# A change to a kernel

A Trainium2 kernel in Tile. Each change is traced through the code before it is run; then its result is given, and at the end why.

## The inputs

From the reference program:

~~~python
D_MODEL = 1024
BATCH = 1
SEQ = 512
DEPTH = 2
EPS = 1e-6
ROPE_THETA = 500000.0
Q_BLOCK = 128
D_FF = 2816
NEG_BIG = -1e30
FORCE_SCORE = 1e9
A_HEADS = 6
A_Q_RANK = 192
A_KV_RANK = 128
A_NOPE = 64
A_ROPE = 32
A_V = 64
B_HEADS = 6
B_KV_GROUPS = 2
B_HPG = B_HEADS // B_KV_GROUPS
B_DH = 64
B_ROT = B_DH // 4
CMP_LEN = 32
CMP_STRIDE = 16
SLC_LEN = 64
SLC_TOPN = 16
WINDOW = 512
C_HEADS = 4
C_DH = 32
C_ROT = C_DH // 4
MIX_WIDTH = A_HEADS * A_V + B_HEADS * B_DH + C_HEADS * 2 * C_DH
A_COLS = A_Q_RANK + A_KV_RANK + A_ROPE
B_COLS = B_HEADS * B_DH + 6 * B_KV_GROUPS * B_DH + 3 * B_HEADS
C_COLS = 3 * C_HEADS * 2 * C_DH
IN_COLS = A_COLS + B_COLS + C_COLS
kernel_name = 'hybrid_mla_nsa_diffattn_macaron'
~~~

The reference program's inputs, by name, type and shape:

~~~text
x: float32 [1, 512, 1024]
positions: int32 [1, 512]
ffn1_norm: float32 [2, 1024]
ffn1_wg: float32 [2, 1024, 2816]
ffn1_wu: float32 [2, 1024, 2816]
ffn1_wd: float32 [2, 2816, 1024]
mix_norm: float32 [2, 1024]
w_in: float32 [2, 1024, 2290]
mla_q_norm: float32 [2, 192]
mla_kv_norm: float32 [2, 128]
mla_w_uq: float32 [2, 192, 576]
mla_w_ukv: float32 [2, 128, 768]
nsa_pe_k: float32 [2, 32, 64]
nsa_pe_v: float32 [2, 32, 64]
nsa_phi_k1: float32 [2, 2048, 64]
nsa_phi_k2: float32 [2, 64, 64]
nsa_phi_v1: float32 [2, 2048, 64]
nsa_phi_v2: float32 [2, 64, 64]
diff_lq1: float32 [2, 32]
diff_lk1: float32 [2, 32]
diff_lq2: float32 [2, 32]
diff_lk2: float32 [2, 32]
diff_sub_norm: float32 [2, 64]
w_out: float32 [2, 1024, 1024]
ffn2_norm: float32 [2, 1024]
ffn2_wg: float32 [2, 1024, 2816]
ffn2_wu: float32 [2, 1024, 2816]
ffn2_wd: float32 [2, 2816, 1024]
final_norm: float32 [1024]
~~~

## The kernel

This version passes the check below. Parts that the changes do not touch are left out, as marked.

~~~python
import math
from itertools import islice
from contextlib import ExitStack
import concourse.bass as bass
import concourse.tile as tile
from concourse import mybir
from concourse._compat import with_exitstack
F32 = mybir.dt.float32
F32R = mybir.dt.float32r
BF16 = mybir.dt.bfloat16
I32 = mybir.dt.int32
AF = mybir.ActivationFunctionType
ALU = mybir.AluOpType
AX = mybir.AxisListType
P = 128
T = 512
NT = T // P
D = 1024
KD = D // P
DFF = 2816
KF = DFF // P
L = 2
EPS = 1e-6
NB = 16
WPAD = 2 * (T + 32)
A_SCALE = 96.0 ** -0.5
B_SCALE = 64.0 ** -0.5
C_SCALE = 32.0 ** -0.5
INV_A = [float.fromhex(v) for v in (
    "0x1.0000000000000p+0", "0x1.c2ef780000000p-2", "0x1.8d27600000000p-3", "0x1.5dc95a0000000p-4",
    "0x1.3411900000000p-5", "0x1.0f53860000000p-6", "0x1.ddee9e0000000p-8", "0x1.a4ee400000000p-9",
    "0x1.72ba420000000p-10", "0x1.46831a0000000p-11", "0x1.1f91f00000000p-12", "0x1.fa8b860000000p-14",
    "0x1.be21880000000p-15", "0x1.88ec200000000p-16", "0x1.5a0f4e0000000p-17", "0x1.30c94e0000000p-18")]
INV_B = [float.fromhex(v) for v in (
    "0x1.0000000000000p+0", "0x1.8d27600000000p-3", "0x1.3411900000000p-5", "0x1.ddee9e0000000p-8",
    "0x1.72ba420000000p-10", "0x1.1f91f00000000p-12", "0x1.be21880000000p-15", "0x1.5a0f4e0000000p-17")]
INV_C = [float.fromhex(v) for v in (
    "0x1.0000000000000p+0", "0x1.3411900000000p-5", "0x1.72ba420000000p-10", "0x1.be21880000000p-15")]
T_POS = [(0, 0), (1, 0), (2, 0), (1, 384)]
C_ID, C_ONE, C_BLK, C_MSK, C_CM, C_C01, C_FRQ, C_SGN, C_END = 0, 128, 256, 384, 512, 640, 768, 771, 774
PLAN = [
    ("c0", "", "f.f..fb.f..f.b.bf..bb...", "p2 p0 cl1 cl2"),
    ("c1", "c0", "f.f..b..ff.f..fbb..bb...", "lat p1 b8 cl3 an"),
    ("c2", "c1", "ff....fbf..f.bb..f.bb...", "t9 ak0 av0"),
    ("c3", "c2", "ff...f.bf.f..bbf..bb...", "b4 aq0 cn0 aq1 b5 b3"),
    ("a0", "c3", "f.bf..b.b.fb...b.", "av1"),
    ("a1", "a0", "f..bbf...bf..b.b..", "aq2 ak1 cn1 phk aq3"),
    ("a2", "a1", "f.b.fb...fb.b..b", "b6"),
    ("a3", "a2", "f...bf.b.f.b.b..b.", "fk aq4 ak2 aq5 phv bq0 bq1 b7 bq2 fv bk00"),
    ("a4", "a3", "f.fb..bfb.b.b..", "v24 v24 kv bk10"),
    ("a5", "a4", "f.bf..bb.fb....b..", "v16 pc v32 vx out"),
    ("b00", "a5", "f..bf...bf.b...b.b.", "o8 pt"),
    ("b01", "b00", "f..bf..bf.b..b..b.", "o8"),
    ("b10", "b01", "f..bf...bf.b...b.b.", "o8"),
    ("b11", "b10", "f..bf...bf.b...b.b.", "o8"),
    ("b20", "b11", "f..bf...bf.b...b.b.", "o8"),
    ("b21", "b20", "f..bf...bf.b...b.b.", "bk01 bk11 o8"),
    ("b30", "b21", "f..bf...bf.b...b.b.", "o8"),
    ("b31", "b30", "f.bf....bfb....b.b.", "o10"),
    ("b40", "b31", "f..bf...bf...bb..b.", "o6"),
    ("b41", "b40", "f..bf...bfb....b.b.", "o8"),
    ("b50", "b41", "f.bfb...fb...b.b.", "o4"),
    ("b51", "b50", "f..fb...bf.b...b.b.", "o12"),
    ("", "b51", "f.bf..b.fb..b.b.", "o8"),
]
SPARE = ('an', 'h6', 'h9', 'ho3', 'ho4', 'hq0', 'hq1', 'hq2', 'hq3', 'w0', 'w2', 'w3', 'w7')
NROW = 2
@with_exitstack
def tile_hybrid_trunk(ctx: ExitStack, tc: tile.TileContext, I, out, dbg=None):
    nc = tc.nc
    pe, ve, sc, gp, sy = nc.tensor, nc.vector, nc.scalar, nc.gpsimd, nc.sync
    cp = ctx.enter_context(tc.tile_pool(name="cp", bufs=1))
    wp = ctx.enter_context(tc.tile_pool(name="wp", bufs=1))
    bp = ctx.enter_context(tc.tile_pool(name="bp", bufs=1))
    tp = ctx.enter_context(tc.tile_pool(name="tp", bufs=1))
    sp = ctx.enter_context(tc.tile_pool(name="sp", bufs=1))
    pp = ctx.enter_context(tc.tile_pool(name="pp", bufs=1, space=bass.MemoryType.PSUM))
    dp = ctx.enter_context(tc.tile_pool(name="dp", bufs=1, space=bass.MemoryType.DRAM))
    uid = [0]
    def nm(s):
        uid[0] += 1
        return f"{s}_{uid[0]}"
    BANKS = {"m": 3, "s": 2, "t": 2, "o": 1}
    ALL = "mstmstmo"
    turn = [0]
    def psum(tags, shape=(P, T)):
        turn[0] += 1
        tag = tags[turn[0] % len(tags)]
        return pp.tile(list(shape), F32, tag=tag, name=nm("ps" + tag), bufs=BANKS[tag])
    def btile(dt=F32R, shape=(P, 2, T)):
        return bp.tile(list(shape), dt, tag="b", name=nm("b"), bufs=NB)
    PAIRS = {"qk": 8, "pt": 4}
    def pair(tag, dt=F32R):
        return bp.tile([P, 2, T], dt, tag=tag, name=nm(tag), bufs=PAIRS[tag])
    def tmp(dt=F32, shape=(P, T)):
        return tp.tile(list(shape), dt, tag="t", name=nm("t"), bufs=6)
    def wide():
        return tp.tile([P, 1280], F32, tag="pn", name=nm("pn"), bufs=4)
    def two():
        w = wide()
        return w[:, 0:T], w[:, T:2 * T]
    def loaded(src):
        t = tp.tile([P, T], F32, tag="xin", name=nm("xin"), bufs=2)
        sy.dma_start(t, src)
        return t
    def small(shape, tag, dt=F32, bufs=2):
        return sp.tile(list(shape), dt, tag=tag, name=nm(tag), bufs=bufs)
    def f32(ap):
        return ap.bitcast(F32) if ap.dtype == F32R else ap
    def split(src, hi, lo, scale=None, eng=ve):
        high = sc.copy(hi, src) if scale is None else sc.mul(hi, src, scale)
        if scale is None:
            eng.tensor_tensor(lo, src, f32(hi), op=ALU.subtract)
        else:
            eng.scalar_tensor_tensor(lo, src, scale, f32(hi), op0=ALU.mult, op1=ALU.subtract)
        return high
    def weight_tiles():
        return (wp.tile([P, 8 * P], F32, tag="raw", name=nm("raw"), bufs=3),
                wp.tile([P, 2, WPAD], F32R, tag="whl", name=nm("whl"), bufs=3))
    def weights(src, rows=P, cols=8 * P, eng=gp):
        raw, hl = weight_tiles()
        sy.dma_start(raw[:rows, :cols], src)
        split(raw[:rows, :cols], hl[:rows, 0, :cols], hl[:rows, 1, :cols], eng=eng)
        return hl
    def move(dst, src):
        return sy.dma_start(f32(dst), f32(src))
    PASS = ((0, 0), (0, 1), (1, 0))
    def mm3(ps, pairs, first=True, last=True):
        n = len(pairs)
        for k, (w, x) in enumerate(pairs):
            for j, (a, b) in enumerate(PASS):
                pe.matmul(ps, w(a), x(b), start=first and k == 0 and j == 0, stop=last and k == n - 1 and j == 2)
    def rsqrt_slow(ps, mul, r):
        ms, y = tmp(), tmp()
        sc.activation(y, ps, AF.Ln, bias=epst, scale=mul)
        sc.activation(ms, ps, AF.Identity, bias=epst, scale=mul)
        sc.activation(y, y, AF.Exp, scale=-0.5)
        gp.tensor_tensor(r, y, y, op=ALU.mult)
        gp.tensor_tensor(r, r, ms, op=ALU.mult)
        sc.activation(r, r, AF.Identity, bias=halft, scale=-0.5)
        gp.tensor_tensor(r, r, y, op=ALU.mult)
        return r
    def rsqrt(ps, mul, r):
        n = ps.shape[1]
        ms, y = tmp()[:, :n], tmp()[:, :n]
        sc.activation(y, ps, AF.Ln, bias=epst, scale=mul)
        ve.tensor_scalar(ms, ps, mul, EPS, op0=ALU.mult, op1=ALU.add)
        sc.activation(y, y, AF.Exp, scale=-0.5)
        ve.scalar_tensor_tensor(r, y, -0.5, y, op0=ALU.mult, op1=ALU.mult)
        ve.tensor_tensor(r, r, ms, op=ALU.mult)
        ve.scalar_tensor_tensor(r, r, 1.5, y, op0=ALU.add, op1=ALU.mult)
        return r
    sc.preload_act_table_set("natural_log_exp_and_others")
    gains = cp.tile([P, 3 * L + 1, KD], F32, name="gains")
    sy.dma_start(gains, I["gains"])
    x0 = [t[:, j] for t in [btile(F32) for _ in range(KD // 2)] for j in range(2)]
    w0 = [weight_tiles() for _ in range(2)]
    H = 4 * P
    for p in range(2):
        for m in range(4 * p, 4 * p + 4):
            sy.dma_start(x0[m], I["xT"][:, m])
            if m % 4 == 0:
                for j in range(2):
                    sy.dma_start(w0[j][0][:, p * H:(p + 1) * H], I["ffn1_gu"][0, 0, j, :, p * H:(p + 1) * H])
    zero = cp.tile([P, T], BF16, name="zero")
    gp.memset(zero, 0.0)
    pz = psum("m")
    for _ in range(10):
        pe.matmul(pz, zero[:, :P], zero, start=True, stop=True)
    cst = cp.tile([P, C_END], F32, name="cst")
    sy.dma_start(cst, I["consts"])
    ident = cst[:, C_ID:C_ID + P]
    ones = cst[:, C_ONE:C_ONE + P]
# ... lines 174 to 176 left out
    idb = cp.tile([P, P], BF16, name="idb")
    mskb = cp.tile([P, 2 * P], BF16, name="mskb")
# ... lines 179 to 181 left out
    epst = cp.tile([P, 1], F32, name="epst")
    gp.memset(epst, EPS)
    halft = cp.tile([P, 1], F32, name="halft")
    gp.memset(halft, 1.5)
    xs = [I["xT"]]
    POOLED = (1, 3, 6)
    class Normed:
        def __init__(self, gi, final=False):
            self.gi, self.final, self.hl, self.acc = gi, final, [], None
            if xs[-1] is not I["xT"] or gi:
                xs.append(dp.tile([P, KD, T], F32, name=nm("xs")))
            self.keep = xs[-1]
        def take(self, m, x, eng=sc):
            if self.keep is not I["xT"] and not self.final:
                sy.dma_start(self.keep[:, m], x)
            if not self.final:
                t = btile()
                self.high = split(x, t[:, 0], t[:, 1], gains[:, self.gi, m:m + 1])
                self.hl.append(t)
            sq = tmp()
            if eng is sc:
                sc.activation(sq, x, AF.Square)
                if self.final and m in POOLED:
                    gp.tensor_scalar(x, x, gains[:, self.gi, m:m + 1], None, op0=ALU.mult)
            else:
                eng.tensor_tensor(sq, x, x, op=ALU.mult)
            if self.acc is not None:
                gp.tensor_tensor(sq, sq, self.acc, op=ALU.add)
            self.acc = sq
        def place(self, m):
            if not self.final:
                return tmp()
            if m % 2 == 0:
                self.pair = btile(F32)
            self.hl.append(self.pair[:, m % 2])
            return self.hl[-1]
        def begin(self, part):
            self.sum = psum(ALL)[:, part]
            pe.matmul(self.sum, ones, self.acc[:, part], start=True, stop=False)
        def end(self, x, part):
            n = part.stop - part.start
            sq = tmp()[:, part]
            sc.activation(sq, x[:, part], AF.Square)
            pe.matmul(self.sum, ones, sq, start=False, stop=True)
            rs = rsqrt(self.sum, 1.0 / D, small([P, T], "rstd")[:, part])
            for m in range(0, KD, 2):
                o = wide()[:, :2 * n].rearrange("p (m t) -> p m t", m=2)
                for j in range(2):
                    if m + j in POOLED:
                        gp.tensor_tensor(o[:, j], self.hl[m + j][:, part], rs, op=ALU.mult)
                    else:
                        ve.scalar_tensor_tensor(o[:, j], self.hl[m + j][:, part], gains[:, self.gi, m + j:m + j + 1], rs, op0=ALU.mult, op1=ALU.mult)
                sy.dma_start(out[:, m:m + 2, part], o)
        def total(self, product, tags="o"):
            self.sum = psum(tags)
            product(self.sum, ones, self.acc, start=True, stop=True)
    tabs = dp.tile([3, 2, P, T], F32, name="tabs")
    def rotary():
        pos_i = tmp(I32)
        sy.dma_start(pos_i, I["positions"].broadcast_to([P, T]))
        pos = tmp()
        ve.tensor_copy(pos, pos_i)
        c1 = 6.28125
        c2 = float.fromhex("0x1.fb4p-10")
        c3 = 2 * math.pi - c1 - c2
        for g in range(3):
            n, r = two()
            ve.tensor_scalar(r, pos, cst[:, C_FRQ + g:C_FRQ + g + 1], None, op0=ALU.mult)
            ve.tensor_scalar(n, r, 1.0 / (2 * math.pi), 12582912.0, op0=ALU.mult, op1=ALU.add)
            ve.tensor_scalar(n, n, -12582912.0, None, op0=ALU.add)
            for c in (c1, c2, c3):
                ve.scalar_tensor_tensor(r, n, -c, r, op0=ALU.mult, op1=ALU.add)
            ve.tensor_scalar(r, r, 3.1415925, -3.1415925, op0=ALU.min, op1=ALU.max)
            s, h = two()
            sc.activation(s, r, AF.Sin)
            sc.activation(h, r, AF.Sin, scale=0.5)
            ve.tensor_scalar(s, s, cst[:, C_SGN + g:C_SGN + g + 1], None, op0=ALU.mult)
            ve.tensor_tensor(h, h, h, op=ALU.mult)
            ve.tensor_scalar(h, h, -2.0, 1.0, op0=ALU.mult, op1=ALU.add)
            sy.dma_start(tabs[g, 0], h)
            sy.dma_start(tabs[g, 1], s)
    last_silu = [None]
    def ffn(l, xn, wgu, wd, nxt, hook=None, begin=None):
        rs = None
        hs = []
        for f in range(KF):
            if f == 4 and hook:
                hook()
            pss = []
            for j in range(2):
                if f == 0 and begin:
                    pss = begin(xn, psum(ALL), psum(ALL))
                    break
                w = weights(wgu[l, f, j], eng=ve)
                pj = psum(ALL)
                mm3(pj, [((lambda a, k=k: w[:, a, k * P:(k + 1) * P]), (lambda b, k=k: xn.hl[k][:, b])) for k in range(KD)])
                pss.append(pj)
            if rs is None:
                xn.total(pe.matmul, ALL)
                rs = rsqrt(xn.sum, 1.0 / D, small([P, T], "rstd"))
            g, u = two()
            ve.tensor_tensor(g, pss[0], rs, op=ALU.mult)
            last_silu[0] = sc.activation(g, g, AF.Silu)
            ve.tensor_tensor(u, pss[1], rs, op=ALU.mult)
            gp.tensor_tensor(u, u, g, op=ALU.mult)
            ht = pair("qk") if f < 8 else pair("pt") if f < 12 else btile()
            split(u, ht[:, 0], ht[:, 1])
            hs.append(ht)
        if nxt.final:
            with tc.issue_after(last_silu[0].ins):
                sc.preload_act_table_set("natural_log_exp_and_others")
        for m in range(KD):
            x = loaded(xn.keep[:, m])
            xo = nxt.place(m)
            ends = nxt.final and m == KD - 1
            ws = []
            for part in (slice(0, T // 2), slice(T // 2, T)) if ends else (slice(0, T),):
                py = psum(ALL)[:, part]
                for c0 in range(0, KF, 8):
                    n = min(8, KF - c0)
                    if c0 // 8 == len(ws):
                        ws.append(weights(wd[l, m, :, c0 * P:(c0 + n) * P], cols=n * P, eng=ve))
                    w = ws[c0 // 8]
                    mm3(py, [((lambda a, k=k: w[:, a, k * P:(k + 1) * P]),
                              (lambda b, k=k: hs[c0 + k][:, b, part])) for k in range(n)],
                        first=c0 == 0, last=c0 + n == KF)
                if ends:
                    nxt.begin(part)
                ve.scalar_tensor_tensor(xo[:, part], py, 0.5, x[:, part], op0=ALU.mult, op1=ALU.add)
                if ends:
                    nxt.end(xo, part)
            if not ends:
                nxt.take(m, xo)
    def begin(xn, *pss):
        for k in range(KD):
            xn.take(k, x0[k], gp)
            for j in range(2):
                raw, hl = w0[j]
                if k % 4 == 0:
                    c = slice(k * P, k * P + H)
                    with tc.issue_after(xn.high.ins):
                        split(raw[:, c], hl[:, 0, c], hl[:, 1, c])
                mm3(pss[j], [((lambda a: hl[:, a, k * P:(k + 1) * P]), (lambda b: xn.hl[k][:, b]))], k == 0, k == KD - 1)
        return pss
    SWAP16 = [(i + 16) % 32 for i in range(32)]
    SWAP8 = [i + 8 if i < 8 else i - 8 if i < 16 else i for i in range(32)]
    SWAP4 = [i + 4 if i < 4 else i - 4 if i < 8 else i for i in range(32)]
    def rope(src, cos, sin, swap, r0=0, r1=P, eng=gp):
        t, sw = tmp()[r0:r1], tmp()[r0:r1]
        ve.stream_shuffle(sw, src, swap)
        ve.tensor_tensor(t, src, cos[r0:r1], op=ALU.mult)
        eng.tensor_tensor(sw, sw, sin[r0:r1], op=ALU.mult)
        eng.tensor_tensor(t, t, sw, op=ALU.add)
        return t
    def tables(g, by):
        t = btile(F32)
        for j in range(2):
            gp.tensor_tensor(t[:, j], loaded(tabs[g, j]), by, op=ALU.mult)
        return t[:, 0], t[:, 1]
    def mm(*args, **kw):
        return tc.keep_in_program_order(pe.matmul(*args, **kw))
    def mm3y(ps, pairs):
        n = len(pairs)
        for k, (w, x) in enumerate(pairs):
            for j, (a, b) in enumerate(PASS):
                mm(ps, w(a), x(b), start=k == j == 0, stop=k == n - 1 and j == 2)
                yield
    def turn_tile(dst, src, idn):
        return tc.keep_in_program_order(pe.transpose(dst, src, idn))
    def scores(passes, out):
        w = wide()
        pn = [w[:, 0:128], w[:, 128:384], w[:, 384:768], w[:, 768:1280]]
        sm = small([P, NT], "sm", bufs=4)
        for tiles in ((1, 0), (2,), (3,)):
            bank = psum("s")
            m = P * len(tiles)
            part, c = {}, 0
            for i in tiles:
                n = (i + 1) * P
                part[i] = bank[:, c:c + n]
                for j, (q, k) in enumerate(passes):
                    mm(part[i], q[:, i * P:n], k[:, :n], start=i == tiles[0] and j == 0, stop=False, skip_group_check=True)
                c += n
            d = tiles[0] * P
            mm(bank[:, d:d + m], idb, mskb[:, :m], start=False, stop=True, skip_group_check=True)
            for i in tiles:
                nmx = small([P, 1], "nmx", bufs=8)
                ve.reduce_max(nmx, part[i], axis=AX.X, negate=True)
                sc.activation(pn[i], part[i], AF.Exp, bias=nmx, accum_out=sm[:, i:i + 1])
            if tiles[0] == NT - 1:
                out += [pn, sm]
            yield
    def turned(pn, pt):
        for b in range(3):
            bank = psum("t")
            for j in range(NT):
                bb, c = T_POS[j]
# ... lines 379 to 384 left out
            t = pair("pt") if b < 2 else tp.tile([P, 2, 2 * P], F32R, tag="pt2", name=nm("pt2"), bufs=2)
            split(bank[:, :n], t[:, 0, :n], t[:, 1, :n])
            pt.append(t)
            yield
    def weigh(po, pt, v, first, last):
        for j in range(NT):
            b, c = T_POS[j]
            ph, pl = (pt[b][:, k, c:c + T - j * P] for k in range(2))
            mm(po[:, j * P:], v[:, j], ph, start=first and j == 0, stop=False, skip_group_check=True)
            mm(po[:64, j * P:], v[:, j, 0:64], pl, start=False, stop=last and j == NT - 1, skip_group_check=True)
            if j == 0:
                yield
        yield
    def fold(po, dst):
        sc.copy(dst, po[64:128])
        ve.tensor_tensor(dst, po[0:64], dst, op=ALU.add)
    def scale_rows(pn, f):
        for i in range(NT):
            if i < NROW:
                sc.mul(pn[i], pn[i], f[:, i:i + 1])
            else:
                ve.tensor_scalar(pn[i], pn[i], f[:, i:i + 1], None, op0=ALU.mult)
# ... lines 407 to 410 left out
        def work(upto):
            nonlocal done
            while queue and (done < upto or queue[0][1] == 0):
                if next(queue[0][0], queue) is queue:
                    queue.pop(0)
                else:
                    done += queue[0][1]
# ... lines 418 to 432 left out
    def mix(l, xn, nxt):
# ... lines 434 to 436 left out
        rs = []
        S = {}
        ot = [None] * 8
        def norm():
            xn.total(mm)
            with tc.issue_after(table_set.ins):
                rs.append(rsqrt(xn.sum, 1.0 / D, small([P, T], "rstd")))
        def norm_token():
            ps = psum("t")
            for i in range(NT):
                turn_tile(ps[:, i * 32:(i + 1) * 32], rs[0][:32, i * P:(i + 1) * P], ident[:32, :32])
            rn = small([P, NT], "rn")
            ve.tensor_copy(rn, ps[:, :P].rearrange("p (i c) -> p i c", i=NT)[:, :, 0])
            rs.append(rn)
        def project(c, done, eng=gp):
            w = weights(I["w_in"][l, c], eng=ve if "w%d" % c in SPARE else eng)
            pj = psum("m")
            yield from mm3y(pj, [((lambda a, k=k: w[:, a, k * P:(k + 1) * P]), (lambda b, k=k: xg[k][:, b])) for k in range(KD)])
            done(pj)
        def project2(c0, c1):
            cs = []
            for c in (c0, c1):
# ... lines 459 to 470 left out
        def scaled(pj, by):
            t = tmp()
            ve.tensor_tensor(t, pj, by, op=ALU.mult)
            return t
        def halves(t, scale=None, eng=ve):
            hl = btile()
            n = t.shape[0]
            split(t, hl[:n, 0], hl[:n, 1], scale, eng)
            return hl
        def park(t):
            d = dp.tile([P] + list(t.shape[1:]), F32, name=nm("park"))
            sy.dma_start(d, f32(t))
            return d
        def values(w2, key, eng=gp):
            w = [weights(w2[l, p], eng=eng) for p in range(2)]
            v = S[key] = [btile(shape=(P, NT, 2, P)) for _ in range(2)]
# ... lines 487 to 497 left out
        def gathered(po, n, s):
            if s == 0:
                S["of"] = tmp()
            fold(po, S["of"][64 * s:64 * s + 64])
            if s == 1:
                ot[n] = halves(S["of"], eng=gp if "ho%d" % n in SPARE else ve)
# ... lines 504 to 518 left out
        def c_done(c, eng=gp):
            def done(pj):
                if "tab" not in S:
                    c_init()
                S[c] = park(halves(rope(pj, *S["tab"], SWAP4, eng=eng), C_SCALE if c < 14 else None))
            return done
        def c_load(h):
            a, s = h // 2, h % 2
            qk = S["cqk", h] = [pair("qk"), pair("qk")]
            for c in range(2):
                src = S[12 + 2 * c + a][64 * s:64 * s + 64].rearrange("(m r) j n -> j r m n", m=2)
                for j in range(3):
                    move(qk[c][32 * j:32 * j + 32], src[PASS[j][1 - c]])
# ... lines 532 to 558 left out
        def c_norm(a):
            pj = psum("t")
            mm(pj, blk, S["csq"], start=True, stop=True)
            of = S["cof"]
            ve.tensor_tensor(of, of, (rsqrt_slow if "cn" in SPARE else rsqrt)(pj, 1.0 / 64, tmp()), op=ALU.mult)
            ot[a] = park(halves(of, S["dn"]))
            yield
        def a_query0(pj):
            mg = S["mg"]
            t = scaled(pj, rs[0])
            q = S["aq0"] = tmp()
            sc.activation(q, t, AF.Square)
            S["ca0"] = halves(t, mg[:, 0:1])
        def a_query1(pj):
            mg = S["mg"]
            t = S["at1"] = scaled(pj, rs[0])
            q = tmp()
            sc.activation(q[:64], t[:64], AF.Square)
            gp.tensor_tensor(S["aq0"][:64], S["aq0"][:64], q[:64], op=ALU.add)
            ca1 = S["ca1"] = halves(t[:64], mg[:64, 1:2])
            kp = rope(t[64:96], loaded(tabs[0, 0]), loaded(tabs[0, 1]), SWAP16, 64, 96)
            split(kp, ca1[64:96, 0], ca1[64:96, 1])
        def a_norm():
# ... lines 582 to 594 left out
            sc.activation(gf, gps[:, :P], AF.Exp, scale=-1.0)
            ve.tensor_scalar(gf, gf, 1.0, None, op0=ALU.add)
            ve.reciprocal(gf, gf)
            yield
        def a_latent0(pj):
            mg = S["mg"] = small([P, 3], "mg")
            sy.dma_start(mg, I["mla_g"][l])
            t = S["at2"] = scaled(pj, rs[0])
            q = S["aq2"] = tmp()
            sc.activation(q, t, AF.Square)
        def a_latent1():
            t = S["at2"]
            pk = psum("t")
            mm(pk, ones, S["aq2"], start=True, stop=True)
            rk = (rsqrt_slow if "al" in SPARE else rsqrt)(pk, 1.0 / P, tmp())
            ve.scalar_tensor_tensor(t, t, S["mg"][:, 2:3], rk, op0=ALU.mult, op1=ALU.mult)
            S["ca2"] = halves(t)
            yield
        def a_weights(a):
            if ("wa", a) not in S:
                S["wa", a] = weights(I["w_a%d" % a][l], cols=(640, 768, 512)[a], eng=ve if "wa%d" % a in SPARE else gp)
            return S["wa", a]
        def a_values(a):
            ca2, w, n = S["ca2"], a_weights(a), a + 1
            v = S["av", a] = bp.tile([P, NT, 2, P], F32R, tag="qk", name=nm("qk"), bufs=PAIRS["qk"])
            vs = [v]
            if a:
                S["av", 2] = btile(shape=(P, NT, 2, P))
                vs.append(S["av", 2])
            for i in range(NT):
                if i * n % NT == 0:
                    pj = psum("m")
                o = i * n % NT * P
                yield from mm3y(pj[:, o:o + n * P], [((lambda b: ca2[:, b, i * P:(i + 1) * P]), (lambda c: w[:, c, 512:512 + n * P]))])
                if (i + 1) * n % NT == 0:
                    t = NT // n
                    p5 = pj.rearrange("p (i a h d) -> p i a h d", i=t, a=n, h=2)
                    for j, v in enumerate(vs):
                        split(p5[:, :, j], v[:, i + 1 - t:i + 1, :, 0:64], v[:, i + 1 - t:i + 1, :, 64:128])
        def a_keys(a):
            ca1, ca2, w = S["ca1"], S["ca2"], a_weights(a)
            pk = psum("m")
            yield from mm3y(pk, [((lambda c: w[:, c, 384:512]), (lambda b: ca2[:, b]))])
            for j in range(2):
                k = S["ak", 2 * a + j] = pair("qk")
                split(pk[64 * j:64 * j + 64], k[0:64, 0], k[0:64, 1])
                move(k[64:96], ca1[64:96])
        def a_query(h):
            a, s = h // 2, h % 2
            w, ca0, ca1, ta = a_weights(a), S["ca0"], S["ca1"], S["ta"]
            q = S["aq", h] = pair("qk")
            pj = psum("m")
            yield from mm3y(pj[:96], [((lambda c: w[:, c, 96 * s:96 * s + 96]), (lambda b: ca0[:, b])),
                                      ((lambda c: w[:64, c, 192 + 96 * s:192 + 96 * s + 96]), (lambda b: ca1[:64, b]))])
            t, sw = tmp(), tmp()
            ve.tensor_tensor(t[:96], pj[:96], ta[:96, 0], op=ALU.mult)
            ve.stream_shuffle(sw[64:96], pj[64:96], SWAP16)
            gp.tensor_tensor(sw[64:96], sw[64:96], ta[64:96, 1], op=ALU.mult)
            gp.tensor_tensor(t[64:96], t[64:96], sw[64:96], op=ALU.add)
            split(t[:96], q[:96, 0], q[:96, 1], eng=gp if "hq%d" % h in SPARE else ve)
        def a_front(h):
            q, k = S["aq", h], S["ak", h]
            o = []
            yield from scores([(q[:96, b], k[:96, c]) for c, b in PASS], o)
            pn, sm = S["a", h] = o
            ve.reciprocal(sm, sm)
            scale_rows(pn, sm)
        def a_back(h):
            a, s = h // 2, h % 2
            pt = []
            yield from turned(S["a", h][0], pt)
            po = psum("o")
            yield from weigh(po, pt, S["av", a][:, :, s], True, True)
            gathered(po, 2 + a, s)
            if s == 1 and a < 2:
                ot[2 + a] = park(ot[2 + a])
        def b_rope(c):
            def done(pj):
                if "tabb" not in S:
                    S["tabb"] = tables(1, rs[0])
                S["b", c] = park(halves(rope(pj, *S["tabb"], SWAP8), B_SCALE if c < 6 else None, gp if "h%d" % c in SPARE else ve))
            return project(c, done)
        def b_token():
            def done(pj):
                S["b", 9] = park(halves(scaled(pj, rs[0]), eng=gp if "h9" in SPARE else ve))
            return project(9, done)
        def compress(n):
            d, phi, pe_t = (S["b", 8], I["phi_k1"], I["pe_k"]) if n == "k" else (S["b", 9], I["phi_v1"], I["pe_v"])
            pt = small([64, 32], "pe", bufs=1)
            sy.dma_start(pt, pe_t[l])
            ph = small([64, 2, 32], "peh", F32R, bufs=1)
            split(pt, ph[:, 0], ph[:, 1])
            xt = wp.tile([P, 2, WPAD], F32R, tag="whl", name=nm("whl"), bufs=3)
            k = xt.rearrange("p j (g n) -> p j g n", g=2)
            src = d.rearrange("(g d) j n -> d j g n", g=2)
            pb = ph.unsqueeze(2).broadcast_to([64, 2, 2, 32])
            for j in range(2):
                move(k[0:64, j, :, 0:T], src[:, j])
                move(k[64:128, j, :, 0:T - 8], src[:, j, :, 8:])
                move(k[0:64, j, :, T:], pb[:, j])
                move(k[64:128, j, :, T:T + 24], pb[:, j, :, 8:])
            xk = xt.rearrange("p j (g n b) -> p j g n b", g=2, b=16)
            w = weights(phi[l], eng=ve if "wp" + n in SPARE else gp)
            pj = psum("m")
            yield from mm3y(pj[:68, :P], [((lambda a, b=b: xk[:, a, :, :, b]), (lambda a, b=b: w[:, a, b * P:(b + 1) * P])) for b in range(8)])
            y = S["y", n] = small([68, P], "cy", bufs=1)
            sc.copy(y, pj[:68, :P])
        def compressed(n):
            pj = psum("m")
            turn_tile(pj[:, :68], S["y", n], ident[:68, :68])
            p3 = pj[:, :68].rearrange("p (g n) -> p g n", g=2)
            y1 = small([64, 2, 34], "y1", bufs=1)
            sc.copy(y1, p3[64:128])
            bias = small([64, 1], "cb")
            ve.tensor_tensor(bias, p3[0:64, 0, 32:33], y1[:, 0, 33:34], op=ALU.add)
            z = small([64, 2, 32], "cz", bufs=1)
            gp.memset(z, 0.0)
            ve.scalar_tensor_tensor(z[:, :, 0:31], p3[0:64, :, 0:31], bias, y1[:, :, 1:32], op0=ALU.add, op1=ALU.add)
            e = small([64, 2, 32], "ce", bufs=1)
            sc.activation(e, z, AF.Exp, scale=-1.0)
            ve.tensor_scalar(e, e, 1.0, None, op0=ALU.add)
            ve.reciprocal(e, e)
            ve.tensor_tensor(z, z, e, op=ALU.mult)
            zh = S["z", n] = small([64, 2, 64], "czh", F32R)
            split(z.rearrange("p g c -> p (g c)"), zh[:, 0], zh[:, 1])
            yield
        def b_queries(i):
            q = pair("qk")
            src = S["b", 3 + i].rearrange("(s d) j n -> j d s n", s=2)
            for j in range(2):
                move(q[64 * j:64 * j + 64], src[j])
            S["q", 2 * i], S["q", 2 * i + 1] = q[:, 0], q[:, 1]
        def compressed0():
            zk, zv = S["z", "k"], S["z", "v"]
            p2h = weights(I["phi2"][l], 64, 192)
            pj = psum("m")
            yield from mm3y(pj[:, :64], [((lambda a: p2h[:64, a, 0:128]), (lambda b: zk[:, b]))])
            kc = S["kc"] = small([P, 2, 2, 32], "kc", F32R, bufs=1)
            split(pj[:, :64].rearrange("p (g c) -> p g c", g=2), kc[:, :, 0], kc[:, :, 1])
            pj = psum("m")
            for g in range(2):
                yield from mm3y(pj[:32, 64 * g:64 * g + 64], [((lambda a: zv[:, a, 32 * g:32 * g + 32]), (lambda b: p2h[:64, b, 128:192]))])
            vc = small([32, 2, P], "vc", F32R, bufs=1)
            split(pj[:32, :P].rearrange("p (g d) -> p g d", g=2), vc[:, :, 0:64], vc[:, :, 64:128])
            vca = S["vca"] = small([P, 6, P], "vca", F32R, bufs=1)
            gp.memset(f32(vca), 0.0)
# ... lines 741 to 743 left out
        def compressed1():
            kc = S["kc"]
            S["ct"] = []
            for i0 in (0, 2):
                t = tmp()
                S["ct"].append(t)
                t4 = t[:, :384].rearrange("p (i h c) -> p i h c", i=2, h=6)
                for i in range(2):
                    p4 = psum("m")[:, :384].rearrange("p (h b c) -> p h b c", h=6, b=2)
                    for h in range(6):
                        mm(p4[:, h], S["q", h][:, (i0 + i) * P:(i0 + i + 1) * P], kc[:, h // 3], start=True, stop=True)
                        yield
                    ve.tensor_tensor(t4[:, i], p4[:, :, 0], cmask[:, i0 + i].unsqueeze(1).broadcast_to([P, 6, 32]), op=ALU.add)
                    ve.tensor_tensor(t4[:, i], p4[:, :, 1], t4[:, i], op=ALU.add)
                mx = small([P, 2, 6], "cmx")
                ve.reduce_max(mx, t4, axis=AX.X)
                ve.tensor_tensor(t4, t4, mx.unsqueeze(3).broadcast_to([P, 2, 6, 32]), op=ALU.subtract)
                sc.activation(t[:, :384], t[:, :384], AF.Exp)
                ve.reduce_sum(mx, t4, axis=AX.X)
# ... lines 763 to 767 left out
        def compressed2():
            pca = S["pca"] = [btile(), btile()]
            cb = [psum("t"), psum("t")]
            for i in range(NT):
                t, o, r = S["ct"][i // 2], i * P, i % 2 * 192
                turn_tile(cb[0][:, o:o + P], t[:, r:r + P], ident)
                turn_tile(cb[1][:64, o:o + P], t[:, r + P:r + 192], ident)
            split(cb[0], pca[0][:, 0], pca[0][:, 1])
            split(cb[1][:64], pca[1][:64, 0], pca[1][:64, 1])
            yield
        def b_keys(c, g):
            k = S["k", c, g] = btile()
            for d in range(2):
                S["last"] = move(k[64 * d:64 * d + 64], S["b", 6 + c][64 * g:64 * g + 64])
        def b_front(h, c):
            k = S["k", c, h // 3]
            o = []
            yield from scores([(S["q", h], k[:, j]) for j in range(2)], o)
            pn, sm = S["b", h, c] = o
            ve.reciprocal(sm, sm)
            ve.tensor_tensor(sm, sm, S["gate"][:, :, 3 * h + 1 + c], op=ALU.mult)
            scale_rows(pn, sm)
# ... lines 790 to 803 left out
        def out_init():
            S["x"] = []
            with tc.issue_after(S["last"].ins):
                for i in range(4):
                    t = btile()
                    move(t, ot[i])
                    ot[i] = t
                for m in range(0, KD, 2):
                    t = btile(F32)
                    sy.dma_start(t, xn.keep[:, m:m + 2])
                    S["x"] += [t[:, 0], t[:, 1]]
        def out_part(m, c0, tags="m"):
            x = S["x"]
            w = weights(I["w_out"][l, m, :, c0 * P:(c0 + 4) * P], cols=4 * P, eng=ve if c0 or "wo" in SPARE else gp)
            py = psum(tags)
            yield from mm3y(py, [((lambda a, k=k: w[:, a, k * P:(k + 1) * P]), (lambda b, k=k: ot[c0 + k][:, b])) for k in range(4)])
            ve.tensor_tensor(x[m], py, x[m], op=ALU.add)
            if c0:
                nxt.take(m, x[m])
        def do(f, *args):
            f(*args)
            return
            yield
# ... lines 827 to 832 left out
        for _ in values(I["w_vc"], "cv", ve):
            pass
        V = values(I["w_vb"], "bv", ve if "wv" in SPARE else gp)
        O = (st for m in range(KD) for st in out_part(m, 0))
        ITEMS = {
# ... lines 838 to 854 left out
        for _ in O:
            pass
        for m in range(KD):
            for _ in out_part(m, 4, ALL):
                pass
    nx = Normed(0)
    for l in range(L):
        xn, nx = nx, Normed(3 * l + 1)
        ffn(l, xn, I["ffn1_gu"], I["ffn1_d"], nx, *((rotary, begin) if l == 0 else ()))
        if dbg == "ffn1":
            break
        xn, nx = nx, Normed(3 * l + 2)
        mix(l, xn, nx)
        if dbg == "mix":
            break
        xn, nx = nx, Normed(3 * l + 3, l == L - 1)
        ffn(l, xn, I["ffn2_gu"], I["ffn2_d"], nx)
    if dbg:
        for m in range(KD):
            sy.dma_start(out[:, m], loaded(nx.keep[:, m]))
        return
def _consts():
# ... lines 877 to 883 left out
    for t in range(NT):
# ... lines 885 to 888 left out
        c[:, C_C01 + 32 * t:C_C01 + 32 * t + 32] = ok
    for g, (inv, per) in enumerate(((INV_A, 32), (INV_B, 64), (INV_C, 32))):
        n = len(inv)
        for p in range(P):
            r = p % per
# ... lines 894 to 897 left out
def _lay(inputs):
    import numpy as np
    v = {k: np.asarray(a) for k, a in inputs.items()}
    o = {"consts": _consts()}
    o["xT"] = v["x"][0].T.reshape(KD, P, T).transpose(1, 0, 2)
    o["positions"] = v["positions"]
    g = [v[n][l] for l in range(L) for n in ("ffn1_norm", "mix_norm", "ffn2_norm")] + [v["final_norm"]]
    o["gains"] = np.stack(g).reshape(3 * L + 1, KD, P).transpose(2, 0, 1)
    for f in ("ffn1", "ffn2"):
        w = np.stack([v[f + "_wg"], v[f + "_wu"]], 1)
        o[f + "_gu"] = w.reshape(L, 2, KD, P, KF, P).transpose(0, 4, 1, 3, 2, 5).reshape(L, KF, 2, P, KD * P)
        o[f + "_d"] = v[f + "_wd"].reshape(L, KF, P, KD, P).transpose(0, 3, 2, 1, 4).reshape(L, KD, P, KF * P)
    B, C = 352, 352 + 1170
    cols = list(range(0, 128)) + list(range(128, 192)) + list(range(320, 352))
    gates = list(range(B + 1152, B + 1170))
    wi = v["w_in"]
    pad = np.zeros((L, D, 14), np.float32)
    bq = list(range(B, B + 384))
    kv = B + 384
    part = {n: list(range(kv + 128 * j, kv + 128 * j + 128)) for j, n in enumerate(("kc", "vc", "ks", "vs", "kw", "vw"))}
    rest = list(range(192, 320)) + bq + part["ks"] + part["kw"] + part["kc"] + part["vc"] + part["vs"] + part["vw"] + list(range(C, C + 768))
    w = np.concatenate([wi[:, :, cols], wi[:, :, gates], pad, wi[:, :, rest]], 2)
    wk = w.reshape(L, 2, KD // 2, P, 18, P)
    o["w_in"] = w.reshape(L, KD, P, 18, P).transpose(0, 3, 2, 1, 4).reshape(L, 18, P, KD * P)[:, :16]
    for n, c in (("w_vb", 10), ("w_vc", 16)):
        o[n] = wk[:, :, :, :, c:c + 2].transpose(0, 1, 3, 2, 4, 5).reshape(L, 2, P, KD * P)
    zero = np.zeros((L, 64), np.float32)
    o["mla_g"] = np.stack([v["mla_q_norm"][:, :P], np.concatenate([v["mla_q_norm"][:, P:], zero], 1), v["mla_kv_norm"]], 2)
    uq = np.concatenate([v["mla_w_uq"], np.zeros((L, 64, 576), np.float32)], 1).reshape(L, 2, P, 3, 192)
    kvw = v["mla_w_ukv"].reshape(L, P, 3, 2, 2, 64)
    vals = kvw[:, :, :, :, 1].reshape(L, P, 3, P)
    keys = kvw[:, :, :, :, 0].reshape(L, P, 3, P)
    for a, n in enumerate(((0,), (1, 2), ())):
        o["w_a%d" % a] = np.concatenate([uq[:, 0, :, a], uq[:, 1, :, a], keys[:, :, a]] + [vals[:, :, j] for j in n], 2)
    for n in "kv":
        ph = v[f"nsa_phi_{n}1"].reshape(L, 2, 2, 8, 64, 64)
        o[f"phi_{n}1"] = ph.transpose(0, 2, 4, 3, 1, 5).reshape(L, P, 8 * P)
        o[f"pe_{n}"] = v[f"nsa_pe_{n}"].transpose(0, 2, 1)
    o["phi2"] = np.concatenate([v["nsa_phi_k2"], v["nsa_phi_k2"], v["nsa_phi_v2"]], 2)
    o["diff_l"] = np.stack([v["diff_lq1"], v["diff_lq2"], v["diff_lk1"], v["diff_lk2"]], 1)
    o["sub_norm"] = np.concatenate([v["diff_sub_norm"], v["diff_sub_norm"]], 1)[:, :, None]
    rows = list(range(768, 1024)) + list(range(768))
    wo = v["w_out"][:, rows]
    o["w_out"] = wo.reshape(L, KD, P, KD, P).transpose(0, 3, 2, 1, 4).reshape(L, KD, P, KD * P)
    return {k: np.ascontiguousarray(a) for k, a in o.items()}
def kernel(**inputs):
    import numpy as _np
    import concourse.bacc as _bacc
    import concourse.tile as _tile
    from concourse import mybir as _mybir
    from concourse.bass_utils import run_bass_kernel_spmd as _run
    nc = _bacc.Bacc("TRN2", target_bir_lowering=False, num_devices=1)
    arrays, args = {}, {}
    for name, a in _lay(inputs).items():
        arrays[f"in_{name}_dram"] = a
        args[name] = nc.dram_tensor(f"in_{name}_dram", a.shape, _mybir.dt.from_np(a.dtype), kind="ExternalInput").ap()
    out = nc.dram_tensor("out_0_dram", (P, KD, T), F32, kind="ExternalOutput").ap()
    with _tile.TileContext(nc, schedule_with_timeline_sim=True) as tc:
        tile_hybrid_trunk(tc, args, out)
    r = _run(nc, [arrays], core_ids=[0])
    got = r.results[0]["out_0_dram"]
    return _np.ascontiguousarray(got.transpose(1, 0, 2).reshape(D, T).T[None])
~~~

## The check

Each version is built for the chip and then run in the instruction-level simulator with its race detector on. The run must end, and the outputs must be finite and agree with the reference within bounds. A version can fail by a data race, a semaphore race, a deadlock, NaN or inf, wrong values, a read of memory that it has not written, or a refusal by the build. The simulator fills memory that was never written with NaN and refuses most reads of bytes that still belong to an earlier tile. Tile gives a tile its slot at its first write; tiles of one tag take their slots in the order in which the code first writes them, while other ready work may be reordered; a deadlock over slots is found when the kernel is built.

## Change 1, to the kernel above

~~~diff
--- before.py
+++ after.py
@@ -65,6 +65,9 @@
 ]
 SPARE = ('an', 'h6', 'h9', 'ho3', 'ho4', 'hq0', 'hq1', 'hq2', 'hq3', 'w0', 'w2', 'w3', 'w7')
 NROW = 2
+NSTD = 5
+RAWS, WHLS = 4, 4
+HALF = T // 2
 @with_exitstack
 def tile_hybrid_trunk(ctx: ExitStack, tc: tile.TileContext, I, out, dbg=None):
     nc = tc.nc
@@ -115,8 +118,8 @@
             eng.scalar_tensor_tensor(lo, src, scale, f32(hi), op0=ALU.mult, op1=ALU.subtract)
         return high
     def weight_tiles():
-        return (wp.tile([P, 8 * P], F32, tag="raw", name=nm("raw"), bufs=3),
-                wp.tile([P, 2, WPAD], F32R, tag="whl", name=nm("whl"), bufs=3))
+        return (wp.tile([P, 8 * P], F32, tag="raw", name=nm("raw"), bufs=RAWS),
+                wp.tile([P, 2, WPAD], F32R, tag="whl", name=nm("whl"), bufs=WHLS))
     def weights(src, rows=P, cols=8 * P, eng=gp):
         raw, hl = weight_tiles()
         sy.dma_start(raw[:rows, :cols], src)
@@ -261,12 +264,98 @@
             sy.dma_start(tabs[g, 0], h)
             sy.dma_start(tabs[g, 1], s)
     last_silu = [None]
+    def halves_of(src):
+        n = src.shape[1]
+        hl = wp.tile([P, 2, WPAD], F32R, tag="whl", name=nm("whl"), bufs=WHLS)
+        split(src, hl[:, 0, :n], hl[:, 1, :n])
+        return hl
+    class Quarters:
+        def __init__(self, xn, rs):
+            self.xn, self.rs = xn, rs
+            self.b11 = [btile(shape=(P, 2, 2, HALF)) for _ in range(2)]
+            self.b2, self.th, self.tl = [], [], []
+        def build(self, j):
+            xq = pair("qk", F32)
+            for i in range(2):
+                k = j + 4 * i
+                ve.scalar_tensor_tensor(xq[:, i], loaded(self.xn.keep[:, k]), gains[:, self.xn.gi, k:k + 1], self.rs, op0=ALU.mult, op1=ALU.mult)
+            b11, b12, b21, b22 = (xq[:, i, h * HALF:(h + 1) * HALF] for i in range(2) for h in range(2))
+            t = bp.tile([P, 4, HALF], F32, tag="qk", name=nm("qk"), bufs=PAIRS["qk"])
+            ve.tensor_tensor(t[:, 0], b11, b12, op=ALU.subtract)
+            ve.scalar_tensor_tensor(t[:, 1], b22, -1.0, t[:, 0], op0=ALU.mult, op1=ALU.subtract)
+            ve.tensor_tensor(t[:, 2], b12, b22, op=ALU.subtract)
+            ve.tensor_tensor(t[:, 3], b21, t[:, 1], op=ALU.add)
+            o = self.b11[j // 2]
+            split(b11, o[:, 0, j % 2], o[:, 1, j % 2])
+            b2 = pair("qk") if j < 2 else btile()
+            split(xq[:, 1], b2[:, 0], b2[:, 1])
+            self.b2.append(b2)
+            th, tl = ((bp.tile([P, 4, HALF], F32R, tag="qk", name=nm("qk"), bufs=PAIRS["qk"]) for _ in range(2)) if j < 2 else
+                      (btile(shape=(P, 4, HALF)) for _ in range(2)))
+            split(t, th, tl)
+            self.th.append(th)
+            self.tl.append(tl)
+        def first(self, j, b):
+            return self.b11[j // 2][:, b, j % 2]
+        def low(self, h):
+            return lambda j, b: self.b2[j][:, b, h * HALF:(h + 1) * HALF]
+        def sum(self, n):
+            return lambda j, b: (self.tl if b else self.th)[j][:, n]
+    def product(ps, w, c0, x, first, last):
+        for j in range(4):
+            for i, (a, b) in enumerate(PASS):
+                mm(ps, w[:, a, c0 + j * P:c0 + (j + 1) * P], x(j, b), start=first and i == j == 0, stop=last and j == 3 and i == 2,
+                   skip_group_check=not first)
+    def gate_up(wgu, l, f, xq):
+        rg, ru = (wp.tile([P, 8 * P], F32, tag="raw", name=nm("raw"), bufs=RAWS) for _ in range(2))
+        sy.dma_start(rg, wgu[l, f, 0])
+        sy.dma_start(ru, wgu[l, f, 1])
+        H = 4 * P
+        a11, a12, a21, a22 = rg[:, :H], rg[:, H:], ru[:, :H], ru[:, H:]
+        st = wide()[:, :2 * H]
+        s2, s3 = st[:, :H], st[:, H:]
+        w1 = halves_of(rg)
+        ve.tensor_tensor(s3, a11, a21, op=ALU.add)
+        ve.tensor_tensor(a21, a21, a22, op=ALU.add)
+        ve.tensor_tensor(s2, a21, a11, op=ALU.add)
+        w2 = halves_of(st)
+        w3 = halves_of(ru)
+        ve.tensor_tensor(a12, a12, s2, op=ALU.add)
+        w4 = halves_of(a12)
+        v1, v2, v3 = (psum(ALL)[:, :HALF] for _ in range(3))
+        t1, t2 = tmp(), tmp()
+        x1, q, r, w = t1[:, :HALF], t1[:, HALF:], t2[:, :HALF], t2[:, HALF:]
+        g, u = two()
+        product(v1, w1, 0, xq.first, True, True)
+        sc.copy(x1, v1)
+        product(v3, w1, H, xq.low(0), True, True)
+        ve.tensor_tensor(g[:, :HALF], v3, x1, op=ALU.add)
+        product(v1, w2, 0, xq.sum(1), False, True)
+        sc.copy(q, v1)
+        product(v2, w2, H, xq.sum(2), True, True)
+        sc.copy(w, v2)
+        product(v1, w3, 0, xq.sum(0), False, True)
+        sc.copy(r, v1)
+        ve.tensor_tensor(u[:, HALF:], w, r, op=ALU.subtract)
+        product(v2, w3, H, xq.sum(3), False, True)
+        ve.tensor_tensor(u[:, :HALF], v2, q, op=ALU.subtract)
+        product(v1, w4, 0, xq.low(1), False, True)
+        sc.activation(g[:, :HALF], g[:, :HALF], AF.Silu)
+        last_silu[0] = sc.activation(g[:, HALF:], v1, AF.Silu)
+        return g, u
     def ffn(l, xn, wgu, wd, nxt, hook=None, begin=None):
         rs = None
-        hs = []
+        hs, late = [], []
+        n_std = NSTD + (1 if begin else 0)
         for f in range(KF):
-            if f == 4 and hook:
-                hook()
+            if f >= n_std:
+                g, u = gate_up(wgu, l, f, xq)
+                if len(late) % 2 == 0:
+                    hp = pair("qk", F32) if len(late) < 4 else btile(F32)
+                h = hp[:, len(late) % 2]
+                late.append(h)
+                gp.tensor_tensor(h, u, g, op=ALU.mult)
+                continue
             pss = []
             for j in range(2):
                 if f == 0 and begin:
@@ -279,18 +368,27 @@
             if rs is None:
                 xn.total(pe.matmul, ALL)
                 rs = rsqrt(xn.sum, 1.0 / D, small([P, T], "rstd"))
+                xq = Quarters(xn, rs)
             g, u = two()
             ve.tensor_tensor(g, pss[0], rs, op=ALU.mult)
             last_silu[0] = sc.activation(g, g, AF.Silu)
             ve.tensor_tensor(u, pss[1], rs, op=ALU.mult)
             gp.tensor_tensor(u, u, g, op=ALU.mult)
-            ht = pair("qk") if f < 8 else pair("pt") if f < 12 else btile()
+            ht = pair("pt") if f < 4 else pair("qk")
             split(u, ht[:, 0], ht[:, 1])
+            hs.append(ht)
+            if f >= n_std - 5 and f < n_std - 1:
+                xq.build(f - n_std + 5)
+        for h in late:
+            ht = pair("qk") if len(hs) % 3 == 2 else btile()
+            split(h, ht[:, 0], ht[:, 1])
             hs.append(ht)
         if nxt.final:
             with tc.issue_after(last_silu[0].ins):
                 sc.preload_act_table_set("natural_log_exp_and_others")
         for m in range(KD):
+            if m == 2 and hook:
+                hook()
             x = loaded(xn.keep[:, m])
             xo = nxt.place(m)
             ends = nxt.final and m == KD - 1
@@ -684,7 +782,7 @@
             sy.dma_start(pt, pe_t[l])
             ph = small([64, 2, 32], "peh", F32R, bufs=1)
             split(pt, ph[:, 0], ph[:, 1])
-            xt = wp.tile([P, 2, WPAD], F32R, tag="whl", name=nm("whl"), bufs=3)
+            xt = wp.tile([P, 2, WPAD], F32R, tag="whl", name=nm("whl"), bufs=WHLS)
             k = xt.rearrange("p j (g n) -> p j g n", g=2)
             src = d.rearrange("(g d) j n -> d j g n", g=2)
             pb = ph.unsqueeze(2).broadcast_to([64, 2, 2, 32])
@@ -946,7 +1044,7 @@
     import concourse.tile as _tile
     from concourse import mybir as _mybir
     from concourse.bass_utils import run_bass_kernel_spmd as _run
-    nc = _bacc.Bacc("TRN2", target_bir_lowering=False, num_devices=1)
+    nc = _bacc.Bacc("TRN2", target_bir_lowering=False, num_devices=1, dynamic_dma_scratch_size=1024)
     arrays, args = {}, {}
     for name, a in _lay(inputs).items():
         arrays[f"in_{name}_dram"] = a
~~~

### Trace

1. Hunks, in the diff's order.
- Constants: `NSTD = 5`, `RAWS, WHLS = 4, 4`, `HALF = 256`.
- `weight_tiles`: tag `raw` goes from 3 to 4 buffers, tag `whl` from 3 to 4.
- New `halves_of` (a `whl` tile), `Quarters` (tags `b` and `qk`), `product`, and `gate_up` (tags `raw`, `pn`, `whl`, `t`, and three PSUM tiles).
- `ffn`: standard trips only for `f < n_std`; later trips use `gate_up` and keep `h` in F32 pairs (`qk`, then `b`). `ht` now takes `pt` for `f < 4`, else `qk`. `xq.build` runs after some trips, a loop splits `late`, and the hook moves to `m == 2`.
- `compress`: `whl` count renamed. `kernel`: `dynamic_dma_scratch_size=1024`.

2. Space. Growth per partition is one `raw` (8*128*4 = 4096 B) plus one `whl` (2*1088*4 = 8704 B), 12800 B. The Trainium skill's SBUF page gives 16 KiB as the descriptor scratch taken from 224 KiB; cutting it to 1024 B returns 15360 B, if the argument counts bytes per partition. That exceeds the growth. Every printed DMA is issued by `sy`, so no software descriptor ring is visibly needed. Other new tiles reuse existing tags at the same 4096 B: `[P, 4, HALF]` is 4*256*4 and `(P, 2, 2, HALF)` is 2*2*256*4. Space closes.

3. Are the seven products recombined with the right signs? Let a11, a12 be the gate halves and a21, a22 the up halves. `t0 = b11-b12`, `t1 = -b22-t0 = b12-b11-b22`, `t2 = b12-b22`, `t3 = b21+t1`. Weights: `s3 = a11+a21`, `S1 = a21+a22`, `s2 = S1+a11`, and the last `a12+s2`.
Gate, first half: `v3 + x1 = a12·b21 + a11·b11`, correct.
`q = a11·b11 + s2·t1`, then `r = q + S1·t0`.
Finally `v1 = r + (a12+s2)·b22`. The a11 terms are b11 + (b12-b11-b22) + b22 = b12. The a21 and a22 terms are (b12-b11-b22) + (b11-b12) + b22 = 0. What remains is a11·b12 + a12·b22, correct.
`u[:, :HALF] = s3·t2 + a22·t3 - q`: a11 gives (b12-b22) - b11 - (b12-b11-b22) = 0; a21 gives b12-b22-b12+b11+b22 = b11; a22 gives b21. Correct.
`u[:, HALF:] = s3·t2 - r`: a11 gives b12-b22-(b12-b22) = 0; a21 gives b12-b22+b22 = b12; a22 gives b22. Correct.

4. In-place weights: `w1 = halves_of(rg)` precedes the overwrite of `a12`; `s3` reads `a21` before `a21` is replaced by S1; `w3 = halves_of(ru)` follows that replacement, as intended. These are tile accesses, so Tile orders them. `w4` fills 512 columns, and `product(v1, w4, 0, ...)` reads exactly columns 0 to 511.

5. PSUM: does accumulation survive the intermediate reads? Each of `v1`, `v2`, `v3` is half of its own bank. The first product starts with `start=True`; later ones use `start=False`. The Trainium skill's PSUM page says the bits remain set after the group's last matmul and that a synchronised mid-group read is allowed. `sc.copy(q, v1)` and its like each follow a product whose last matmul has `stop=True`, ordered by Tile. The `t` and `pn` tiles are FP32 SBUF tiles, legal for ScalarE and VectorE.

6. `whl`: one `gate_up` writes w1 to w4, filling four slots. The next w1 waits only for the two products of the earlier w1, both already ahead in PE order. `raw` needs two of four, `pn` two of four. No cycle.

7. Tag `b`: the eight `xn.hl` tiles live through the last standard trip. Quarters adds two `b11`, plus `b2`, `th`, `tl` for j = 2 and 3, which is 2+6 = 8. The sum is 16, equal to `NB`. In layer 0 the four `x0` tiles end with `begin`, so their slots come back.

8. Tag `qk`, 8 slots. For j < 2, `b2 = pair("qk")` and `th, tl` also take `qk`: three tiles per build, six after j = 0 and 1. Their readers are `low` and `sum` in every `gate_up`, up to f = 21, so none is released before then. Each build additionally needs `xq` and `t` at the same time: `ve.tensor_tensor(t[:, 0], b11, b12, ...)` writes `t` while reading `xq`. That makes 6+2 = 8 at j = 2, full but possible.

9. First FFN of layer 0, with `begin` given: `n_std = 6`, so builds run under `f >= 1 and f < 5`.
- f = 0: `ht` in `pt`, no build.
- f = 1, 2, 3: `ht` in `pt` (four slots used in all), builds j = 0, 1, 2. After j = 2 its `xq` and `t` are released; 6 `qk` remain.
- f = 4: `ht = pair("pt") if f < 4 else pair("qk")` gives `qk`. `split(u, ht...)` writes it, the seventh. It is kept in `hs` for the down projection.
- Then `build(3)`: `xq` is the eighth. `t` needs a ninth.

10. Can any of the eight be released first? `xq` cannot: the instruction waiting for a slot, the first write of `t`, is itself a reader of `xq`, and later `t` operations read it too. `ht(4)` ends after the down projection, which needs all `late` values, hence `gate_up`, hence `self.th[3]`, hence `t`. The six others end with `gate_up` at f = 21. Could the order avoid it? Tiles of a tag are first written in code order, and `ht(4)` precedes `xq` and `t`. The wait is a closed cycle on any schedule.

11. Is this confined to the `begin` call? Without it, `n_std = 5` and builds run at f = 0 to 3, all before `ht(4)`; they fit. Then `ht(4)` is the seventh. `hp = pair("qk", F32) if len(late) < 4` takes an eighth at late 0 and a ninth at late 2, while six Quarters tiles are still read by coming trips. `hp` of late 0 is read only by the loop after f = 21. The same count of nine against eight appears, so the count is not an accident of one branch.

12. Hook at `m == 2`: `rotary` writes `tabs` before `mix` reads it, by code order and Tile's DRAM dependency; its `pos` and `two()` tiles are short-lived. It closes.

13. Weighing: the algebra, the in-place sums and the accumulation hold. The slot demand on `qk` is nine against eight in the first FFN built, on every schedule and before any instruction executes. The forecast is a deadlock over slots, found when the kernel is built.

Verdict before the run: it deadlocks (chance of passing: 4 in 100).

### Result

The version deadlocked.

~~~text
DeadlockException: Deadlock detected!
Tile cz_825_5244 (needed by I-5245, InstMemset from kernel.py::809) is waiting for a slot of tag 'cz' of pool 'sp' (bufs=1); all of that tag's slots are held by cz_778_5035.
Tile vca_2415_15429 (needed by I-15430, InstMemset from kernel.py::838) is waiting for a slot of tag 'vca' of pool 'sp' (bufs=1); all of that tag's slots are held by vca_861_5424.
Tile pe_2282_14809 (needed by I-14810, InstDMACopy from kernel.py::782) is waiting for a slot of tag 'pe' of pool 'sp' (bufs=1); all of that tag's slots are held by pe_794_5095.
Tile peh_795_5097 (needed by I-5098, InstTensorCopy from kernel.py::114) is waiting for a slot of tag 'peh' of pool 'sp' (bufs=1); all of that tag's slots are held by peh_729_4806.
Tile xin_367_2903 (needed by I-2904, InstDMACopy from kernel.py::107) is waiting for a slot of tag 'xin' of pool 'tp' (bufs=2); all of that tag's slots are held by xin_337_2666, xin_348_2758.
Tile qk_93_592 (needed by I-593, InstTensorTensor from kernel.py::284) is waiting for a slot of tag 'qk' of pool 'bp' (bufs=8); all of that tag's slots are held by qk_49_332, qk_50_335, qk_51_336, qk_64_421, qk_65_424, qk_66_425, qk_89_582, qk_90_585.
Tile raw_146_1039 (needed by I-1041, InstDMACopy from kernel.py::311) is waiting for a slot of tag 'raw' of pool 'wp' (bufs=4); all of that tag's slots are held by raw_119_796, raw_120_797, raw_132_917, raw_133_918.
Tile whl_123_807 (needed by I-808, InstTensorCopy from kernel.py::114) is waiting for a slot of tag 'whl' of pool 'wp' (bufs=4); all of that tag's slots are held by whl_109_685, whl_110_688, whl_111_692, whl_122_801.
If the tiles on a line above must be live at the same time, raise bufs= for their tag or give some of them another tag.
  line 1053, in kernel: with _tile.TileContext(nc, schedule_with_timeline_sim=True) as tc:
~~~

## Trying a fix

Steps 9 to 11 found it: `qk_93` is `t` of build 3, shut out by six Quarters tiles (49 to 51, 64 to 66), `qk_89` (`ht` of `f == 4`) and `qk_90` (`xq`). Builds must precede that `ht`; step 11's second `hp` leaves `qk` too, both of them under `begin`.

~~~diff
--- before.py
+++ after.py
@@ -352,5 +352,5 @@
                 g, u = gate_up(wgu, l, f, xq)
                 if len(late) % 2 == 0:
-                    hp = pair("qk", F32) if len(late) < 4 else btile(F32)
+                    hp = pair("qk", F32) if len(late) < 2 and not begin else btile(F32)
                 h = hp[:, len(late) % 2]
                 late.append(h)
@@ -378,6 +378,6 @@
             split(u, ht[:, 0], ht[:, 1])
             hs.append(ht)
-            if f >= n_std - 5 and f < n_std - 1:
-                xq.build(f - n_std + 5)
+            if f < 4:
+                xq.build(f)
         for h in late:
             ht = pair("qk") if len(hs) % 3 == 2 else btile()
~~~

Builds now peak at 6+2 `qk` tiles before any `ht` enters that tag. Afterwards `qk` holds six Quarters tiles plus two `ht` under `begin`, or one `ht` and one `hp` otherwise: eight. Tag `b` holds eight Quarters and eight `hp` tiles, exactly `NB`, once `xn.hl` ends. There is no spare slot, and SBUF space or numerical error could still show a second fault, but the counts close. Chance of passing: 80 in 100.

The patched version passed the check.

The run confirms that both hunks together cure the deadlock for the check; neither was run alone, and the patched version was not run on a chip. The seven-product scheme stays. Given up: under `begin` the builds no longer wait a trip, and its two `hp` tiles in `qk` go to `b`, as does the second one without `begin`. "Builds must precede that `ht`" is too strong: a tag with a free slot for the scratch `t` would also lift that ninth demand.

## Why change 1 failed

The rule comes from `bufs=PAIRS["qk"]`: eight slots, and once all are held a new tile's first write waits until a holder's last use is done. An instruction that reads one tile of a tag while first writing another needs both slots at once.

Before the change, the FFN put only the `ht` of its first eight trips in `qk`: exactly eight, with no scratch and no operands of later trips beside them.

On a chip. The build stops while the instructions are being ordered, so no program exists and nothing reaches a chip.

The trace in hindsight. The forecast was right, and steps 8 to 10 decided it.

Step 11's count of nine recounts correctly, but no run showed what it does, since the first FFN stops sooner. The patched version removes it by leaving one `hp` in `qk` without `begin` and none with it.

Step 7 stops its count of tag `b` before the `hp` tiles. In the patched version eight of them join the eight Quarters tiles there after `xn.hl` ends, again sixteen.

Step 2 made its space count depend on `dynamic_dma_scratch_size` counting bytes per partition. The passing run shows that the build accepts the space, but not what the argument counts.

To carry over. When a change puts long-lived operands and short-lived scratch on one slot tag, count the live tiles at each first write, including the inputs of the instruction that needs the new slot, and repeat the count for each call variant, here with and without `begin`. A count above `bufs=` only makes the write wait; it deadlocks when no holder's last use can come before that write.
